# A change to a kernel

A Trainium2 kernel in raw Bass. Each change is traced through the code before it is run; then its result is given, and at the end why.

## The inputs

From the reference program:

~~~python
D_MODEL = 1024
BATCH = 1
SEQ = 1024
DEPTH = 2
DEC_BATCH = 1
DEC_SEQ = 32
PAST_LEN = 128
CHUNK = 64
N_MIXERS = 2
N_LAYERS_A = (DEPTH + 1) // 2
N_LAYERS_B = DEPTH // 2
A_HEADS = 16
A_HEAD_DIM = D_MODEL // A_HEADS
A_KV_HEADS = 4
A_GROUP = A_HEADS // A_KV_HEADS
IDX_HEADS = 8
IDX_DIM = 64
TOPK_MAX = 256
A_QBLOCK = CHUNK
A_Q_COLS = A_HEADS * A_HEAD_DIM
A_KV_COLS = A_KV_HEADS * A_HEAD_DIM
IDX_Q_COLS = IDX_HEADS * IDX_DIM
A_SPLITS = (A_Q_COLS, A_Q_COLS + A_KV_COLS, A_Q_COLS + 2 * A_KV_COLS,
            A_Q_COLS + 2 * A_KV_COLS + IDX_Q_COLS, A_Q_COLS + 2 * A_KV_COLS + IDX_Q_COLS + IDX_DIM)
A_IN_COLS = A_SPLITS[-1] + IDX_HEADS
IDX_SCALE = IDX_DIM ** -0.5 * IDX_HEADS ** -0.5
B_HEADS = 8
B_HEAD_DIM = D_MODEL // (2 * B_HEADS)
B_QBLOCK = 128
B_IN_COLS = 3 * B_HEADS * 2 * B_HEAD_DIM
D_FF = -(-8 * D_MODEL // (3 * 256)) * 256
PLE_DIM = 256
ALPHA = (2 * DEPTH) ** 0.25
BETA = (8 * DEPTH) ** -0.25
LN_EPS = 1e-5
_drawn_inputs = setup_inputs
def setup_inputs(seed: int = 0) -> dict:
    key = jax.random.key(seed)
    ks = jax.random.split(key, 24)
    n = jax.random.normal
    f32 = jnp.float32
    return {
        'x_prompt': n(ks[0], (BATCH, SEQ, D_MODEL), f32),
        'x_sample': n(ks[1], (DEC_BATCH, DEC_SEQ, D_MODEL), f32),
        'cache_a_k': n(ks[2], (N_LAYERS_A, DEC_BATCH, PAST_LEN, A_KV_HEADS, A_HEAD_DIM), f32),
        'cache_a_v': n(ks[3], (N_LAYERS_A, DEC_BATCH, PAST_LEN, A_KV_HEADS, A_HEAD_DIM), f32),
        'cache_a_kidx': n(ks[4], (N_LAYERS_A, DEC_BATCH, PAST_LEN, IDX_DIM), f32),
        'cache_b_k': n(ks[5], (N_LAYERS_B, DEC_BATCH, PAST_LEN, B_HEADS, 2 * B_HEAD_DIM), f32),
        'cache_b_v': n(ks[6], (N_LAYERS_B, DEC_BATCH, PAST_LEN, B_HEADS, 2 * B_HEAD_DIM), f32),
        'p_prompt': n(ks[7], (DEPTH, BATCH, SEQ, PLE_DIM), f32),
        'p_sample': n(ks[8], (DEPTH, DEC_BATCH, DEC_SEQ, PLE_DIM), f32),
        'a_w_in': n(ks[9], (N_LAYERS_A, D_MODEL, A_IN_COLS), f32) * D_MODEL ** -0.5,
        'a_w_out': n(ks[10], (N_LAYERS_A, A_Q_COLS, D_MODEL), f32) * (A_Q_COLS ** -0.5 * BETA),
        'b_w_in': n(ks[11], (N_LAYERS_B, D_MODEL, B_IN_COLS), f32) * D_MODEL ** -0.5,
        'b_lambda': n(ks[12], (N_LAYERS_B, 4, B_HEAD_DIM), f32) * 0.1,
        'b_subln': 1.0 + 0.02 * n(ks[13], (N_LAYERS_B, 2 * B_HEAD_DIM), f32),
        'b_w_out': n(ks[14], (N_LAYERS_B, 2 * B_HEADS * B_HEAD_DIM, D_MODEL), f32) * ((2 * B_HEADS * B_HEAD_DIM) ** -0.5 * BETA),
        'ffn_w13': n(ks[15], (DEPTH, D_MODEL, 2 * D_FF), f32) * D_MODEL ** -0.5,
        'ffn_w2': n(ks[16], (DEPTH, D_FF, D_MODEL), f32) * (D_FF ** -0.5 * BETA),
        'ple_w_proj': n(ks[17], (DEPTH, PLE_DIM, D_MODEL), f32) * (PLE_DIM ** -0.5 * BETA),
        'ple_w_gate': n(ks[18], (DEPTH, D_MODEL, D_MODEL), f32) * D_MODEL ** -0.5,
        'ln_gain': 1.0 + 0.02 * n(ks[19], (DEPTH, 2, D_MODEL), f32),
        'ln_bias': 0.02 * n(ks[20], (DEPTH, 2, D_MODEL), f32),
    }
def setup_inputs(seed=0):
    import zlib
    import numpy as np
    out = dict(_drawn_inputs(seed))
    spreads = {}
    factors = {}
    for name, (base, spread) in spreads.items():
        noise = np.random.default_rng([zlib.crc32(name.encode()), seed]).standard_normal(out[name].shape)
        drawn = base * np.exp(spread * noise) if base else spread * noise
        out[name] = __import__('jax').numpy.asarray(drawn.astype(out[name].dtype))
    for name, factor in factors.items():
        out[name] = (out[name] * factor).astype(out[name].dtype)
    return out
~~~

## The kernel

This version passes the check below. Parts that the changes do not touch are left out, as marked.

~~~python
import itertools
import math
from contextlib import ExitStack
import concourse.bass as bass
from concourse import mybir
ALU = mybir.AluOpType
ACT = mybir.ActivationFunctionType
F32 = mybir.dt.float32
F32R = mybir.dt.float32r
BF16, I16, I32 = mybir.dt.bfloat16, mybir.dt.int16, mybir.dt.int32
P = 128
D = 1024
KC = D // P
SEQ, NEW, PAST = 1024, 32, 128
TOK = SEQ + NEW
PIECES = 3
SLOTS = 6
TP = TOK // PIECES
QT = SEQ // P
SAMPLE = QT
CHUNK = 64
KV = 4
IDXH, IDXD = 8, 64
# ... lines 24 to 41 left out
QI0, KI0 = 1536, 2048
KEYCOLS = TOK + PAST
VBLK = QT + 2
VNEW, VCACHE = QT, QT + 1
# ... lines 46 to 49 left out
def logit_parts(tile):
    if tile == SAMPLE:
        return [(0, P, TOK), (P, NEW, SEQ)]
    L = keys_of(tile)
# ... lines 54 to 74 left out
def load_unit(c, sp, phase, i, u, parts, kc):
    s, n = turn(phase, i, u)
    sp.wait_ge(c.split[s], 2 * n + 2)
    for dst, src in parts:
        sp.dma_start(dst(c.w_raw[s][:, 0:kc]), src).then_inc(c.loaded[s], 32 // len(parts))
def whole(t):
# ... lines 81 to 95 left out
def piece_done(c, mm, t, sem, s):
    mm.then_inc(sem, 1) if t < PIECES - 1 else mm.then_inc(c.used[s], 1)
def await_piece(c, eng, phase, i, u, t, sem, before):
    if t < PIECES - 1:
        eng.wait_ge(sem, 2 * before + t + 1)
# ... lines 101 to 103 left out
def product(c, out, terms):
    last, n = None, 0
    for (wh, wl), (xh, xl) in terms:
        for w, x in ((wh, xh), (wh, xl), (wl, xh)):
            last = c.nc.tensor.matmul(out, w, x, start=(n == 0), stop=(n == 3 * len(terms) - 1))
            n += 1
    return last
def unit_product(c, out, s, kc, xh, xl, t, cols=P):
    return product(c, out, [((c.w_hi[s][:, k, 0:cols], c.w_lo[s][:, k, 0:cols]),
                             (xh[:, k, piece(t)], xl[:, k, piece(t)])) for k in range(kc)])
def piece(t):
    return slice(TP * t, TP * t + TP)
def bank(c, b, n=512):
    return c.psum[:, 512 * b:512 * b + n]
A_BLOCKS = {"keys": 19072, "vals": 28544, "v_col": 38944, "rows": 43168, "small": 47264, "shared": 47776}
def load_index(c):
# ... lines 120 to 126 left out
    qi = c.at("qi", [P, 4, TOK], F32, base)
    ki = c.at("ki", [P, KEYCOLS], F32, base + 16896)
    kw_nat = c.at("kiw_nat", [P, 9, 72], F32, base + 21632)
    cache = c.at("kidx_cache", [P, IDXD], F32, base + 24224)
    kw = c.at("kiw", [72, TOK], F32, A_BLOCKS["v_col"])
    c.qi, c.ki = qi, ki
    s_x = [c.sem(f"x_loaded{j}") for j in range(4)]
    s_par = c.sem("params_loaded")
    s_t, s_hi, s_lo = c.sem("x_transposed"), c.sem("x_hi_done"), c.sem("x_lo_done")
# ... lines 136 to 145 stand in the diff
        return slice(P * t, P * t + rows(t))
    def half_bank(t, b):
        n = rows(t)
        return bank(c, RING[(2 * t + b) % 4], 4 * n).rearrange("p (k t) -> p k t", k=4)
    def sync(sp):
        def x_tile(t):
# ... lines 152 to 161 stand in the diff
        weights(0)
        for t in (3, 4, 5):
# ... lines 164 to 172 left out
        sp.dma_start(cache[:, :], c.dram["cache_a_kidx"][0, 0]).then_inc(s_ca, 16)
        for u in (2, 3, 4):
            weights(u)
        for x in (0, 1):
            load_unit(c, sp, "attnA", 0, x, [(whole, w[:, :, 1024 + P * x:1024 + P * x + P])], KC)
        sp.wait_ge(s_nat, 3)
        sp.dma_start(c.dram["new_a_kidx_prompt"][0, 0].rearrange("(t p) d -> p t d", p=P),
                     kw_nat[:, 0:QT, 0:IDXD]).then_inc(s_out, 16)
        sp.dma_start(c.dram["new_a_kidx_sample"][0, 0], kw_nat[0:NEW, QT, 0:IDXD]).then_inc(s_out, 16)
    def pool(g):
        nc.gpsimd.memset(c.zeros[:, :], 0.0).then_inc(s_c, 1)
        nc.gpsimd.memset(c.ident[:, :], 0.0).then_inc(s_c, 1)
# ... lines 185 to 192 left out
        for u in range(5):
            split_unit(c, g, "index", 0, u, KC)
    def tensor(pe):
        def turn_x(t):
            n = rows(t)
            pe.wait_ge(s_x[GROUP[t]], 16 * GROUP.count(GROUP[t]))
            for b in (0, 1):
                if t >= 2:
                    pe.wait_ge(s_lo, 2 * t + b - 3)
                for k in range(4):
                    mm = nc.tensor.transpose(half_bank(t, b)[:, k], nat[0:n, t, P * (4 * b + k):P * (4 * b + k) + P],
                                             c.ident[0:n, 0:n])
                mm.then_inc(s_t, 1)
        def project(u, t):
            s = unit_ready(c, pe, "index", 0, u)
            if u == 0:
                pe.wait_ge(s_lo, (6, 12, 18)[t])
# ... lines 210 to 217 stand in the diff
        pe.wait_ge(s_c, 4)
        for t in range(4):
            turn_x(t)
        project(0, 0)
        turn_x(4)
        turn_x(5)
        project(0, 1)
# ... lines 225 to 246 stand in the diff
                act.wait_ge(s_t, 2 * t + b + 1)
# ... lines 248 to 257 stand in the diff
        for t in (6, 7, 8):
# ... lines 259 to 271 stand in the diff
        for x in range(8):
            for m in (0, 1):
                head = 4 * (2 * (x // 4) + m) + x % 4
                nc.vector.memset(c.q_scale[64 * m:64 * m + 64, x:x + 1], -0.125 * 2.0 ** ((head + 1) / 2))
        for t in range(9):
            for b in (0, 1):
                v.wait_ge(s_hi, 2 * t + b + 1)
                nc.vector.tensor_tensor(c.x_lo[:, 4 * b:4 * b + 4, tokens(t)], half_bank(t, b),
                                        c.x_hi[:, 4 * b:4 * b + 4, tokens(t)].bitcast(F32), ALU.subtract).then_inc(s_lo, 1)
        v.wait_ge(s_c, 5)
        nc.vector.scalar_tensor_tensor(out=c.dist[:, :], in0=c.dist[:, :], scalar=-1.0, in1=c.dist[:, :],
                                       op0=ALU.mult, op1=ALU.max).then_inc(s_c, 1)
        v.wait_ge(s_par, 80)
        for m in (0, 1):
            nc.vector.tensor_tensor_reduce(lamp[:, :], lam[:, P * m:P * m + 64], lam[:, P * m + 64:P * m + P],
                                           1.0, 0.0, ALU.mult, ALU.add, lsum[:, m:m + 1]).then_inc(s_l, 1)
# ... lines 288 to 291 left out
        nc.vector.tensor_scalar(c.rms_gain[:, :], c.params[:, 64:65], 1.0 - LAMBDA_INIT, None,
                                ALU.mult).then_inc(s_lo, 1)
        for t in range(PIECES):
            v.wait_ge(s_kw, t + 1)
            for m in (0, 1):
                nc.vector.tensor_copy(ki[64 * m:64 * m + 64, piece(t)], kw[0:64, piece(t)]).then_inc(s_k, 1)
        v.wait_ge(s_nt, 3)
        nc.vector.tensor_copy(kw_nat[:, 0:7, :], bank(c, 6, 504).rearrange("p (t n) -> p t n", n=72)).then_inc(s_nat, 1)
        nc.vector.tensor_copy(kw_nat[:, 7, :], bank(c, 7, 72)).then_inc(s_nat, 1)
        nc.vector.tensor_copy(kw_nat[0:NEW, 8, :], c.psum[0:NEW, 512 * 7 + 72:512 * 7 + 144]).then_inc(s_nat, 1)
        v.wait_ge(s_nat, 3)
        nc.vector.tensor_scalar(c.idx_w[:, 0:QT, :], kw_nat[:, 0:QT, 64:72], IDX_SCALE, None, ALU.mult).then_inc(s_nat, 1)
        nc.vector.tensor_scalar(c.idx_w[0:NEW, QT, :], kw_nat[0:NEW, QT, 64:72], IDX_SCALE, None,
                                ALU.mult).then_inc(s_nat, 1)
        v.wait_ge(s_l, 3)
# ... lines 307 to 320 stand in the diff
        v.wait_ge(s_nat, 5)
    c.keys_ready, c.banks_read, c.inputs_read, c.constants_set = keys_ready, banks_read, inputs_read, constants_set
    c.kidx_stored = lambda eng: eng.wait_ge(s_out, 32)
    return sync, pool, tensor, scalar, vector
def mixer_a(c):
    nc = c.nc
    name = "attnA"
    keys = c.at("keysA", [P, 2, KEYCOLS], F32, A_BLOCKS["keys"])
    vals = c.at("valsA", [P, VBLK, KV, 65], F32, A_BLOCKS["vals"])
    v_col = c.at("v_colA", [P, TOK], F32, A_BLOCKS["v_col"])
# ... lines 331 to 344 left out
    bits = level[:, :].bitcast(I32)
    bound = c.psum[:, 512:518]
# ... lines 347 to 353 stand in the diff
    queries = c.o_col
    S = lambda n: c.sem(n + "A")
    s_dot, s_relu, s_acc, s_top = c.sem("dots"), c.sem("relu_done"), c.sem("scores_added"), c.sem("top_steps")
    s_level, s_signs, s_flip, s_mask = S("level_set"), S("signs_counted"), S("scores_flipped"), S("mask_steps")
    s_piece, s_drained, s_rt, s_rows = S("pieces"), S("pieces_read"), S("rows_transposed"), S("rows_read")
    s_ones, s_cache, s_kout, s_vout = S("ones_set"), S("cache_loaded"), [S("k_rows_stored0"), S("k_rows_stored1")], S("v_rows_stored")
    s_logit, s_read, s_exp = S("logits"), S("logits_read"), S("exp_done")
    s_tr, s_cpa, s_cpv, s_pv = S("probs_transposed"), S("probsT_act"), S("probsT_dve"), S("outputs")
# ... lines 362 to 368 left out
    subs = [(n, t, part) for n in range(12) for t in range(PIECES) for part in range(3)]
    cells = [(t, ch, part) for t in (7, 6, 5, 4, 3, 2, SAMPLE) for ch in range(4)
# ... lines 371 to 378 stand in the diff
    ranked = list(range(2, QT))
    slope = lambda c2, m, h: 2.0 ** (-(4 * (2 * c2 + m) + h + 1) / 2)
# ... lines 381 to 384 left out
        at = P * (QT - 1 - t) if t < QT else SEQ - 2 * P
# ... lines 386 to 388 left out
    def key_parts(t):
        if t == SAMPLE:
            return [(0, P, TOK), (P, NEW, SEQ)]
        L = keys_of(t)
# ... lines 393 to 395 left out
    def cell_keys(x):
        t, _, part = cells[x]
        if t == SAMPLE:
            return PAST + NEW, [(0, P, TOK), (P, NEW, SEQ)]
# ... lines 400 to 406 stand in the diff
        c2, j, i = p // 4, p // 2 % 2, p % 2
        return t, c2, j, i
# ... lines 409 to 411 left out
    def turns(g):
        gs = groups(g // 8)
        return [(m, j) for m in (0, 1) for j in range(len(gs))]
    turns_before, act_before, dve_before = [0], [0], [0]
    for g in range(STEPS):
        n = len(turns(g))
# ... lines 418 to 423 stand in the diff
        return (range(0, 4), range(4, 8), (QT,))[r]
    def sync(sp):
        def weights(n):
# ... lines 427 to 432 left out
            else:
                at = (1024 if kind == "K" else 1280) + P * x
                parts = [(whole, w[:, :, at:at + P])]
            load_unit(c, sp, name, *unit(n), parts, KC)
        def k_out(x, r):
            k = 3 * x + r
            sp.wait_ge(s_rows, row_order.index((x, r)) + 1)
# ... lines 440 to 467 left out
            split_unit(c, g, name, *unit(n), KC)
    def tensor(pe):
# ... lines 470 to 477 stand in the diff
                    rows = slice(64 * m, 64 * m + 64)
                    mm = nc.tensor.matmul(cell_bank(x, m, n, a, size), c.qi[rows, ch, q:q + n],
                                          c.ki[rows, key:key + size], start=True, stop=True)
                    if a == parts[-1][0]:
                        mm.then_inc(s_dot, 1)
# ... lines 483 to 491 stand in the diff
                mm = nc.tensor.matmul(o, x[s][:, k, :], y[:, k, piece(t)], start=(j == 0), stop=(j == 23))
            if part == 2:
                piece_done(c, mm, t, s_piece, s)
            if (n, t, part) in ROWS_AFTER:
                turn_rows(*ROWS_AFTER[(n, t, part)])
        def turn_rows(n, r):
            k = row_order.index((n, r))
            kind, x = UNITS[n]
            pe.wait_ge(s_drained, 3 * n + (2, 3, 3)[r])
# ... lines 501 to 503 left out
            for j, t in enumerate(row_tiles(r)):
                cols = height(t)
                src = keys[:, x, P * t:P * t + cols] if kind == "K" else v_col[:, P * t:P * t + cols]
# ... lines 507 to 511 left out
        def logits(g):
# ... lines 513 to 517 left out
            for a, size, key in parts:
                for m in (0, 1):
                    rows = slice(64 * m, 64 * m + 64)
                    mm = nc.tensor.matmul(c.psum[0:n, 1024 * m + a:1024 * m + a + size],
                                          queries[rows, 4 * c2 + 2 * i + j, q:q + n], keys[rows, c2, key:key + size],
                                          start=True, stop=True)
                    if a == parts[-1][0]:
                        mm.then_inc(s_logit, 1)
# ... lines 526 to 535 stand in the diff
                                         c.ident[0:n, 0:n])
            mm.then_inc(s_tr, 1)
        def multiply(g, k):
            t, c2, jj, i = heads(g)
            n = height(t)
            m, j = turns(g)[k]
# ... lines 542 to 550 left out
            for x, blk in enumerate(gs[j]):
                size = NEW if blk == VNEW else P
                mm = nc.tensor.matmul(c.psum[0:n, at:at + 65], pt[0:size, k, x, 0:n], vals[0:size, blk, 2 * c2 + m, :],
                                      start=(j == 0 and x == 0), stop=(j == len(gs) - 1 and x == len(gs[j]) - 1))
            mm.then_inc(s_pv, 1)
        def turn_outputs(grp):
            t = grp // 4
            n = height(t)
            pe.wait_ge(s_norm, grp + 1)
            for m in (0, 1):
# ... lines 561 to 584 stand in the diff
                    turn_over(g - 2, k + 2)
            if g >= 4 and g % 2 == 0:
                turn_outputs((g - 4) // 2)
    def scalar(act):
        def drain(n, t):
# ... lines 590 to 596 stand in the diff
                ins = nc.scalar.activation(v_col[:, piece(t)], src, ACT.Copy)
            else:
                c2, h = x // 4, x % 4
                ins = nc.scalar.activation(queries[:, 4 * c2 + 2 * (h % 2) + h // 2, piece(t)], src, ACT.Copy,
                                           scale=c.q_scale[:, x:x + 1])
            ins.then_inc(s_drained, 1)
        def rows(n, r):
            kind, x = UNITS[n]
            k = row_order.index((n, r))
# ... lines 606 to 619 left out
            else:
                ins = nc.scalar.activation(vals[0:NEW, VNEW, 2 * x:2 * x + 2, 0:64],
                                           b[0:NEW, 0:P].rearrange("p (h d) -> p h d", h=2), ACT.Copy)
            ins.then_inc(s_rows, 1)
        def after(sub):
            n, t, part = sub
            if part == 2:
                drain(n, t)
            if sub in ROWS_AFTER:
                rows(*ROWS_AFTER[sub])
# ... lines 630 to 633 left out
            nc.scalar.activation(prob[0:n, sl, m, 0:L], prob[0:n, sl, m, 0:L], ACT.Exp,
                                 bias=lowest[0:n, 2 * sl + m:2 * sl + m + 1], scale=-1.0).then_inc(s_exp, 1)
        def copy_turned(g, k):
# ... lines 637 to 642 stand in the diff
                nc.scalar.activation(pt[0:NEW, k, 1, 0:NEW], b[0:NEW, 1, 0:NEW], ACT.Copy).then_inc(s_cpa, 1)
            else:
                e = len(groups(t)[j])
                nc.scalar.activation(pt[:, k, 0:e, :], b[:, 0:e], ACT.Copy).then_inc(s_cpa, 1)
        def take_output(grp):
# ... lines 648 to 651 left out
            src = bank(c, 6 + grp % 2, 2 * P).rearrange("p (m q) -> p m q", m=2)[:, :, 0:n]
            dst = c.o_col[:, 4 * c2:4 * c2 + 4, P * t:P * t + n].rearrange("p (m j) q -> p m j q", j=2)[:, :, j]
            nc.scalar.activation(dst, src, ACT.Copy).then_inc(s_oe, 1)
# ... lines 655 to 664 stand in the diff
        act.wait_ge(s_flip, 1)
# ... lines 666 to 671 stand in the diff
        for b in range(31):
            act.wait_ge(s_level, b + 1)
# ... lines 674 to 678 left out
            for sub in in_pass(b):
                after(sub)
        for g in range(STEPS + 3):
            n = len(turns(g - 2)) if 2 <= g < STEPS + 2 else 0
# ... lines 683 to 687 left out
                copy_turned(g - 2, 2)
            if g < STEPS:
# ... lines 690 to 695 stand in the diff
        for t in (0, 1):
            nc.vector.tensor_copy(score(t), dist_of(t)).then_inc(s_top, 1)
# ... lines 698 to 701 left out
        for x, (t, ch, part) in enumerate(cells):
            n, L, size = height(t), keys_of(t), cell_keys(x)[0]
            sums = score(t)[:, 512 * part:512 * part + size]
            for m in (0, 1):
                h = 2 * ch + m
                if m == 0:
# ... lines 708 to 717 stand in the diff
                nc.vector.memset(score(t)[0:64, L - CHUNK:L], BARRED).then_inc(s_flip if t == ON_ACT[0] else s_top, 1)
                done += t != ON_ACT[0]
# ... lines 720 to 735 left out
        nc.vector.tensor_scalar(sign[:, :], above[:, :], 2.0, -1.0, ALU.mult, ALU.add).then_inc(s_flip, 1)
# ... lines 737 to 745 left out
        for t in ON_DVE:
            nc.vector.tensor_scalar(score(t), score(t), sign[:, t - 2:t - 1], None, ALU.mult).then_inc(s_top, 1)
        done += ND
        v.wait_ge(s_top, done)
        v.sem_inc(s_level, 1)
        for b in range(31):
# ... lines 752 to 760 left out
            nc.vector.tensor_scalar(level_bits[:, :], missed[:, :], 0.0, float(2 ** bit), ALU.is_lt,
                                    ALU.mult).then_inc(s_top, 1)
            v.wait_ge(s_top, done + 2)
            nc.vector.scalar_tensor_tensor(out=bits, in0=level_bits[:, :], scalar=2 ** bit // 2, in1=bits,
                                           op0=ALU.bitwise_or, op1=ALU.bitwise_xor).then_inc(s_level, 1)
            done += 2
            v.wait_ge(s_level, b + 2)
        nc.vector.tensor_scalar(level[:, ND:6], level[:, ND:6], -1.0, None, ALU.mult).then_inc(s_top, 1)
        v.wait_ge(s_top, done + 1)
        nc.vector.scalar_tensor_tensor(out=level[:, :], in0=level[:, :], scalar=TINY, in1=level[:, :], op0=ALU.is_ge,
                                       op1=ALU.mult).then_inc(s_mask, 1)
# ... lines 772 to 774 left out
        def settle():
# ... lines 776 to 778 left out
            nc.vector.tensor_scalar(above[:, a], level[:, a], 1.25 * 2.0 ** -24, None, ALU.mult).then_inc(s_mask, 1)
# ... lines 780 to 792 left out
            nc.vector.tensor_tensor(above[:, a], above[:, a], missed[:, a], ALU.mult).then_inc(s_mask, 1)
# ... lines 794 to 797 left out
        def masking(t):
# ... lines 799 to 803 left out
            nc.vector.tensor_scalar(y, y, level[:, j:j + 1], sign[:, j:j + 1], ALU.subtract, ALU.mult).then_inc(s_mask, 1)
# ... lines 805 to 821 left out
            nc.vector.scalar_tensor_tensor(out=tied, in0=order, scalar=count[:, j:j + 1], in1=tied, op0=ALU.is_gt,
                                           op1=ALU.mult).then_inc(s_mask, 1)
# ... lines 824 to 835 left out
        def mask_sample():
# ... lines 837 to 846 left out
            nc.vector.tensor_scalar(y, y, TAKEN_BELOW, BIG, ALU.is_ge, ALU.mult).then_inc(s_mask, 1)
# ... lines 848 to 852 left out
        def read_logits(g, m):
# ... lines 854 to 856 left out
            nc.vector.tensor_tensor_reduce(prob[0:n, sl, m, 0:L], c.psum[0:n, 1024 * m:1024 * m + L], score(t),
                                           slope(c2, m, 2 * j + i), -LOWEST, ALU.add, ALU.min,
                                           lowest[0:n, 2 * sl + m:2 * sl + m + 1]).then_inc(s_read, 1)
        def copy_turned(g, k):
# ... lines 861 to 866 stand in the diff
                nc.vector.tensor_copy(pt[0:NEW, k, 1, 0:NEW], b[0:NEW, 1, 0:NEW]).then_inc(s_cpv, 1)
            else:
                e = len(groups(t)[j])
                nc.vector.tensor_copy(pt[:, k, 0:e, :], b[:, 0:e]).then_inc(s_cpv, 1)
        def scale_outputs(grp):
            n = height(grp // 4)
            v.wait_ge(s_pv, turns_before[2 * grp + 2])
# ... lines 874 to 877 left out
            nc.vector.tensor_tensor(o_nat[0:n, grp % 2].rearrange("p m i d -> p (m i) d"), o[:, :, 0:64],
                                    inv.to_broadcast([n, 4, 64]), ALU.mult).then_inc(s_norm, 1)
        c.kidx_stored(v)
# ... lines 881 to 910 left out
def attention_b(c):
    nc = c.nc
    at = 0
# ... lines 914 to 931 left out
    late = c.late
    assert at <= SAMPLE_OUT
    assert c.base + at <= c.end, (c.base + at, c.end)
    S = lambda n: c.sem(n + "B")
    s_piece, s_col, s_hi, s_drained = S("pieces"), S("columns_copied"), S("pieces_hi"), S("pieces_read")
# ... lines 937 to 945 left out
    V, K, Q = 0, 1, 2
# ... lines 947 to 962 left out
    def piece_bank(h, u, t):
        return ROWS if h == 0 and u == K else MAIN
# ... lines 965 to 983 left out
        at = ((2 * D, D, 0)[u]) + P * h
# ... lines 985 to 1019 left out
    def tensor(pe):
        def first_bank_read(u, t):
# ... lines 1022 to 1027 left out
            elif u == K:
                pe.wait_ge(s_drained, t)
            elif t == 0:
                pe.wait_ge(s_col, columns_to(0, V, 2))
            else:
                pe.wait_ge(s_drained, 3 + t)
        def bank_read(h, n):
            if n < 3:
                pe.wait_ge(s_col, 6 * h + n + 1)
            else:
                pe.wait_ge(s_drained, 6 * h + n - 2)
        def project(h, u, t):
            s = unit_ready(c, pe, name, *unit(h, u))
            n = 3 * u + t
            b = piece_bank(h, u, t)
            if h == 0:
                first_bank_read(u, t)
            elif n == 0:
                bank_read(h - 1, 8)
            else:
                bank_read(h, n - 1)
            if h == 0:
                late.x_ready(pe, (3, 6, 9)[t])
            last = unit_product(c, bank(c, b, TP), s, KC, c.x_hi, c.x_lo, t)
            piece_done(c, last, t, s_piece, s)
        def turn_rows(h, r):
# ... lines 1054 to 1059 left out
            else:
                pe.wait_ge(s_drained, 3)
# ... lines 1062 to 1074 left out
        def logits(g):
            h, t = divmod(g, 9)
            q, hb = first_query(t), h % 2
            pe.wait_ge(s_drained, 6 * h + (4 if t < 2 else 5 if t < 5 else 6))
# ... lines 1079 to 1150 left out
    def scalar(act):
        def project(h, u, t):
            piece_ready(act, h, u, t)
            src = bank(c, piece_bank(h, u, t), TP)
            if u == V:
                nc.scalar.activation(col[:, piece(t)], src, ACT.Copy).then_inc(s_col, 1)
            elif u == K:
                nc.scalar.activation(k_hi[:, h % 2, piece(t)], src, ACT.Copy).then_inc(s_hi, 1)
                nc.scalar.activation(column(h, u)[:, piece(t)], src, ACT.Copy).then_inc(s_col, 1)
            else:
                if h == 0 and t == 0:
                    late.rows_stored(act)
                nc.scalar.activation(q_hi[:, piece(t)], src, ACT.Copy, scale=-0.125 / slope(h)).then_inc(s_hi, 1)
        def rows(h, r):
# ... lines 1165 to 1170 left out
            if r < 2:
                nc.scalar.activation(vals[:, h % 2, 4 * r:4 * r + 4, :], b.rearrange("p (t d) -> p t d", t=4),
                                     ACT.Copy).then_inc(s_rows, 1)
            else:
                nc.scalar.activation(vals[0:NEW, h % 2, VNEW, :], b[0:NEW, 0:P], ACT.Copy).then_inc(s_rows, 1)
# ... lines 1176 to 1180 left out
        def copy_turned(g):
# ... lines 1182 to 1184 left out
            for j, gr in enumerate(groups(t)):
                act.wait_ge(s_tr, groups_before[g] + j + 1)
                b = bank(c, 4 + j).rearrange("p (x q) -> p x q", x=4)
                if t == SAMPLE:
                    nc.scalar.activation(pt[:, 0, 0, :], b[:, 0], ACT.Copy)
                    nc.scalar.activation(pt[0:NEW, 0, 1, :], b[0:NEW, 1], ACT.Copy).then_inc(s_pt, 1)
                else:
                    nc.scalar.activation(pt[:, j, 0:len(gr), :], b[:, 0:len(gr)], ACT.Copy).then_inc(s_pt, 1)
# ... lines 1193 to 1198 left out
        def take_output(g):
# ... lines 1200 to 1202 left out
            src = bank(c, 4)[P - n:P, 0:P]
# ... lines 1204 to 1243 left out
    def vector(v):
        def project(h, u, t):
            if u == V:
                return
            v.wait_ge(s_hi, 6 * h + 3 * (u - 1) + t + 1)
            src = bank(c, piece_bank(h, u, t), TP)
            if u == K:
                v.wait_ge(s_col, columns_to(h, K, t))
                nc.vector.tensor_tensor(k_lo[:, h % 2, piece(t)], src, k_hi[:, h % 2, piece(t)].bitcast(F32),
                                        ALU.subtract).then_inc(s_drained, 1)
            else:
                nc.vector.scalar_tensor_tensor(out=q_lo[:, piece(t)], in0=src, scalar=-0.125 / slope(h),
                                               in1=q_hi[:, piece(t)].bitcast(F32), op0=ALU.mult,
                                               op1=ALU.subtract).then_inc(s_drained, 1)
        def rows(h, r):
# ... lines 1259 to 1267 left out
            else:
                nc.vector.tensor_copy(k_hi[:, h % 2, TOK:KEYCOLS], b[:, P:2 * P]).then_inc(s_chi, 1)
# ... lines 1270 to 1342 left out
def out_norm(c, kind):
# ... lines 1344 to 1355 left out
    part, mv, coef = c.at("ln_part" + kind, [P, 2, 6], F32, 77824), c.at("ln_mv" + kind, [P, 2], F32, 77888), \
        c.at("ln_coef" + kind, [P, 4], F32, 77920)
    S = lambda n: c.shared_sem("out_" + n)
# ... lines 1359 to 1381 left out
    def sync(sp):
# ... lines 1383 to 1395 left out
        for t in range(T):
# ... lines 1397 to 1400 left out
            if A:
                src = c.x_rows[P * t:P * t + P, :] if t < QT else c.dram["x_sample"][0]
            else:
                src = resid[tokens(t), :]
# ... lines 1405 to 1596 left out
def ffn_norm(c, layer):
# ... lines 1598 to 1607 left out
    part = c.at("ln_part" + tag, [P, 2, 2, 6], F32, 84224)
    mv, coef = c.at("ln_mv" + tag, [P, 2, 2], F32, 84352), c.at("ln_coef" + tag, [P, 2, 4], F32, 84384)
    S = lambda n: c.shared_sem("ffn_" + n)
    s_pn, s_pt, s_ph, s_pl = S("p_loaded"), S("p_transposed"), S("p_hi_done"), S("p_lo_done")
    s_gp, s_sg, s_pp, s_t, s_acc = S("gate_pieces"), S("gate_done"), S("ple_pieces"), S("gated"), S("ple_added")
# ... lines 1613 to 1618 left out
    N = lambda n: c.shared_sem("norm_" + n)
# ... lines 1620 to 1622 left out
    s_out = [N(f"x_rows_stored{j}") for j in range(3)]
# ... lines 1624 to 1634 left out
    L = PAIRS - 1
    G_BANK, U_BANK, D_BANKS = 6, 7, (2, 3, 7)
    BANKS = (6, 7, 2, 3, 4, 5, 0, 1)
    def at(b, n=512):
        return bank(c, BANKS[b], n)
# ... lines 1640 to 1659 left out
        before = (None, 0, 1, 2, 3, None, 4, 5, 6)[t]
# ... lines 1661 to 1731 left out
        late = c.late = Core()
        late.turn, late.back, late.stats, late.root, late.coefs = turn_rows, turn_back, stats, root, coefs
        late.normal, late.gained, late.high, late.low, late.rows_stored = normal, gained, high, low, rows_stored
        late.outputs_summed = lambda eng: eng.wait_ge(s_da, added(2, KC - 1))
        late.rows_scaled = lambda eng: eng.wait_ge(s_x, b_x + T)
        late.gate_read = lambda eng: eng.wait_ge(s_si, b_si + 3 + last_count(1, 2))
        late.x_ready = lambda eng, n: eng.wait_ge(s_lo, n)
# ... lines 1739 to 1804 left out
    def tensor(pe):
# ... lines 1806 to 1858 left out
        with pe.Fori(0, L) as i:
            for j in (0, 1):
                s = unit_ready(c, pe, fn, i, 2 * j)
                for t in range(PIECES):
# ... lines 1863 to 1865 left out
                    last = unit_product(c, at(t, TP), s, KC, c.x_hi, c.x_lo, t)
                    piece_done(c, last, t, s_g, s)
                s = unit_ready(c, pe, fn, i, 2 * j + 1)
                for t in range(PIECES):
# ... lines 1870 to 1874 left out
                    last = unit_product(c, at(3 + t, TP), s, KC, c.x_hi, c.x_lo, t)
# ... lines 1876 to 2174 left out
def program(nc, drams):
    with ExitStack() as ctx:
# ... lines 2177 to 2179 left out
        c.sem = lambda n: ctx.enter_context(nc.semaphore(n))
# ... lines 2181 to 2186 left out
        def sb(n, shape, dt=F32):
            return ctx.enter_context(nc.sbuf_tensor(n, shape, dt))
        c.x_rows = c.dram["x_prompt"].rearrange("b t d -> (b t) d")
        c.psum = ctx.enter_context(nc.psum_tensor("psum", [P, 8 * 512], F32))
        c.x_hi, c.x_lo = sb("x_hi", [P, KC, TOK], F32R), sb("x_lo", [P, KC, TOK], F32R)
        c.o_col = sb("o_col", [P, KC, TOK])
# ... lines 2193 to 2195 left out
        c.zeros, c.ident = sb("zeros", [P, 1]), sb("ident", [P, P])
# ... lines 2197 to 2203 left out
        c.at = lambda n, shape, dt, off: nc.alloc_sbuf_tensor_at(n, shape, dt, offset=c.base + off)
# ... lines 2205 to 2278 left out
~~~

## The check

Each version is built for the chip and then run in the instruction-level simulator with its race detector on. The run must end, and the outputs must be finite and agree with the reference within bounds. A version can fail by a data race, a semaphore race, a deadlock, NaN or inf, wrong values, a read of memory that it has not written, or a refusal by the build. The simulator fills memory that was never written with NaN and refuses most reads of bytes that still belong to an earlier tile.

## Change 1, to the kernel above

~~~diff
--- before.py
+++ after.py
@@ -136,10 +136,12 @@
     s_c, s_l = c.sem("const_steps"), c.sem("lambda_steps")
     s_p, s_q, s_k = c.sem("idx_pieces"), c.sem("idx_queries_copied"), c.sem("idx_keys_copied")
     s_kw, s_nt, s_nat = c.sem("kiw_copied"), c.sem("kiw_transposed"), c.sem("kiw_nat_done")
-    s_ca, s_out = c.sem("kidx_cache_loaded"), c.sem("kidx_stored")
+    s_ca, s_out, s_kc = c.sem("kidx_cache_loaded"), c.sem("kidx_stored"), c.sem("idx_cache_keys_copied")
     w = c.dram["a_w_in"][0].rearrange("(k p) n -> p k n", p=P)
     GROUP = (0, 1, 1, 2, 2, 2, 3, 3, 3)
     RING = (4, 5, 6, 7)
+    KIW = 3
+    query_unit = lambda u: u - (u > KIW)
     def rows(t):
         return P if t < QT else NEW
     def tokens(t):
@@ -152,10 +154,11 @@
             src = c.x_rows[tokens(t), :] if t < QT else c.dram["x_sample"][0]
             sp.dma_start(nat[0:rows(t), t], src).then_inc(s_x[GROUP[t]], 16)
         def weights(u):
-            if u < 4:
-                load_unit(c, sp, "index", 0, u, [(whole, w[:, :, QI0 + P * u:QI0 + P * u + P])], KC)
-            else:
-                load_unit(c, sp, "index", 0, 4, [(lambda t: t[:, :, 0:72], w[:, :, KI0:KI0 + 72])], KC)
+            if u != KIW:
+                at = QI0 + P * query_unit(u)
+                load_unit(c, sp, "index", 0, u, [(whole, w[:, :, at:at + P])], KC)
+            else:
+                load_unit(c, sp, "index", 0, u, [(lambda t: t[:, :, 0:72], w[:, :, KI0:KI0 + 72])], KC)
         x_tile(0)
         x_tile(1)
         x_tile(2)
@@ -210,8 +213,8 @@
             elif u >= 2:
                 pe.wait_ge(s_q, 3 * (u - 2) + t + 1)
             b = 3 * (u % 2) + t
-            last = unit_product(c, bank(c, b, TP) if u < 4 else c.psum[0:72, 512 * b:512 * b + TP], s, KC,
-                                c.x_hi, c.x_lo, t, P if u < 4 else 72)
+            n = P if u != KIW else 72
+            last = unit_product(c, c.psum[0:n, 512 * b:512 * b + TP], s, KC, c.x_hi, c.x_lo, t, n)
             piece_done(c, last, t, s_p, s)
         for s in range(SLOTS):
             pe.sem_inc(c.used[s], 1)
@@ -225,22 +228,25 @@
         for t in (6, 7, 8):
             turn_x(t)
         project(0, 2)
-        for u in range(1, 5):
+        for u in range(1, KIW + 1):
             for t in range(PIECES):
                 project(u, t)
+        project(4, 0)
         pe.wait_ge(s_par, 80)
         nc.tensor.transpose(bank(c, 6)[:, 0:66], par[:, :], c.ident[0:66, 0:66]).then_inc(s_t, 1)
         pe.wait_ge(s_ca, 16)
-        pe.wait_ge(s_q, 12)
-        nc.tensor.transpose(c.psum[0:64, 512 * 3:512 * 3 + P], cache[:, :], c.ident[:, :]).then_inc(s_nt, 1)
+        nc.tensor.transpose(c.psum[0:64, 512 * 7 + 256:512 * 7 + 256 + P], cache[:, :], c.ident[:, :]).then_inc(s_nt, 1)
+        project(4, 1)
         pe.wait_ge(s_kw, 3)
         pe.wait_ge(s_lo, 19)
+        pe.wait_ge(s_kc, 2)
         for t in range(9):
             b, at = (6, t) if t < 7 else (7, t - 7)
             q, n = P * t, P if t < QT else NEW
             mm = nc.tensor.transpose(bank(c, b)[0:n, 72 * at:72 * at + 72], kw[:, q:q + n], c.ident[0:72, 0:72])
             if t in (6, 8):
                 mm.then_inc(s_nt, 1)
+        project(4, 2)
     def scalar(act):
         def x_high(t):
             for b in (0, 1):
@@ -248,10 +254,11 @@
                 nc.scalar.activation(c.x_hi[:, 4 * b:4 * b + 4, tokens(t)], half_bank(t, b), ACT.Copy).then_inc(s_hi, 1)
         def drain(u, t):
             await_piece(c, act, "index", 0, u, t, s_p, u)
-            if u < 4:
-                nc.scalar.activation(qi[:, u, piece(t)], bank(c, 3 * (u % 2) + t, TP), ACT.Copy).then_inc(s_q, 1)
-            else:
-                nc.scalar.activation(kw[:, piece(t)], c.psum[0:72, 512 * t:512 * t + TP], ACT.Copy).then_inc(s_kw, 1)
+            b = 3 * (u % 2) + t
+            if u != KIW:
+                nc.scalar.activation(qi[:, query_unit(u), piece(t)], bank(c, b, TP), ACT.Copy).then_inc(s_q, 1)
+            else:
+                nc.scalar.activation(kw[:, piece(t)], c.psum[0:72, 512 * b:512 * b + TP], ACT.Copy).then_inc(s_kw, 1)
         for t in range(6):
             x_high(t)
         drain(0, 0)
@@ -259,13 +266,16 @@
             x_high(t)
         drain(0, 1)
         drain(0, 2)
-        for u in range(1, 5):
+        for u in range(1, KIW + 1):
             for t in range(PIECES):
                 drain(u, t)
+        drain(4, 0)
         act.wait_ge(s_nt, 1)
         for m in (0, 1):
-            nc.scalar.activation(ki[64 * m:64 * m + 64, TOK:KEYCOLS], c.psum[0:64, 512 * 3:512 * 3 + P],
-                                 ACT.Copy).then_inc(s_k, 1)
+            nc.scalar.activation(ki[64 * m:64 * m + 64, TOK:KEYCOLS], c.psum[0:64, 512 * 7 + 256:512 * 7 + 256 + P],
+                                 ACT.Copy).then_inc(s_kc, 1)
+        drain(4, 1)
+        drain(4, 2)
         act.wait_ge(s_l, 2)
         nc.scalar.activation(lsum[:, 2:4], lsum[:, 0:2], ACT.Exp).then_inc(s_l, 1)
     def vector(v):
@@ -307,14 +317,16 @@
         nc.vector.tensor_tensor(c.neg_lam[:, :], lsum[:, 3:4], lsum[:, 2:3], ALU.subtract).then_inc(s_l, 1)
         v.wait_ge(s_l, 4)
         nc.vector.tensor_scalar(c.neg_lam[:, :], c.neg_lam[:, :], -LAMBDA_INIT, None, ALU.add).then_inc(s_l, 1)
-    def keys_ready(pe):
-        pe.wait_ge(s_q, 12)
-        pe.wait_ge(s_k, 8)
+    def keys_ready(pe, x):
+        if x == 0:
+            pe.wait_ge(s_kc, 2)
+            pe.wait_ge(s_k, 6)
+        pe.wait_ge(s_q, 11 + x)
     def banks_read(pe):
         pe.wait_ge(s_nat, 3)
     def inputs_read(sp):
         sp.wait_ge(s_nt, 3)
-        sp.wait_ge(s_k, 8)
+        sp.wait_ge(s_k, 6)
         sp.wait_ge(s_l, 4)
     def constants_set(v):
         v.wait_ge(s_c, 6)
@@ -347,7 +359,8 @@
     level_bits = c.psum[:, 520:526].bitcast(I32)
     assert small <= A_BLOCKS["shared"]
     sh = A_BLOCKS["shared"]
-    relu = [c.at(f"relu{j}", [P, 2, 512], F32, sh + 24480 + 4096 * j) for j in (0, 1)]
+    o_flat = c.o_col[:, :, :].rearrange("p k t -> p (k t)")
+    relu = [o_flat[:, 5 * TOK + 1024 * j:5 * TOK + 1024 * j + 1024].rearrange("p (m k) -> p m k", m=2) for j in range(3)]
     junk = {t: c.at(f"junk{t}", [P, keys_of(t)], BF16, sh + 2048 * (t - 2)) for t in range(2, QT)}
     prob = c.at("probA", [P, 3, 2, SEQ], F32, sh)
     pt = c.at("ptA", [P, 4, 4, P], F32, sh + 24576)
@@ -371,8 +384,17 @@
              for part in range(2 if 4 <= t < SAMPLE else 1)]
     sub_after = {x: n for n, x in enumerate((*range(1, 32, 3), *range(32, len(cells), 2)))}
     FIRST = len(sub_after)
-    LEFT = len(subs) - FIRST
-    in_pass = lambda b: subs[FIRST + LEFT * b // 31:FIRST + LEFT * (b + 1) // 31]
+    BESIDE = (2, 2, 2, 1, 1, 1)
+    LEFT = len(subs) - FIRST - sum(BESIDE)
+    late = subs[FIRST + LEFT:]
+    beside = lambda g: late[sum(BESIDE[:g]):sum(BESIDE[:g + 1])]
+    EARLY = -(-FIRST // 3)
+    bank_of = [6 if q < EARLY else (4, 5, 6)[(q - EARLY) % 3] if q < 33 else (1, 3, 1)[q - 33] for q in range(36)]
+    reader_of = [max([p + 1 for p in range(q) if bank_of[p] == bank_of[q]], default=0) for q in range(36)]
+    piece_bank = lambda q: bank(c, bank_of[q], TP)
+    BETWEEN = 3
+    between = subs[FIRST:FIRST + BETWEEN]
+    in_pass = lambda b: subs[FIRST + BETWEEN + (LEFT - BETWEEN) * b // 31:FIRST + BETWEEN + (LEFT - BETWEEN) * (b + 1) // 31]
     ON_ACT = (6, 7)
     ON_DVE = (2, 3, 4, 5)
     NA, ND = len(ON_ACT), len(ON_DVE)
@@ -400,7 +422,7 @@
         size = min(512, keys_of(t) - 512 * part)
         return size, [(0, size, 512 * part)]
     def cell_bank(x, m, n, a, size):
-        at = 512 * (2 * (x % 2) + m) + a
+        at = 512 * (2 * (x % 3) + m) + a
         return c.psum[0:n, at:at + size]
     def heads(g):
         t, p = divmod(g, 8)
@@ -418,6 +440,8 @@
         turns_before.append(turns_before[-1] + n)
         act_before.append(act_before[-1] + n // 2)
         dve_before.append(dve_before[-1] + n // 2)
+    def buffer_read(g, k):
+        return turns_before[g - 1] + min(k + 1, len(turns(g - 1))) if g else 0
     def unit(n):
         return n // 2, n % 2
     def row_tiles(r):
@@ -470,8 +494,8 @@
         def dots(x):
             t, ch, part = cells[x]
             q, n = P * t, height(t)
-            if x >= 2:
-                pe.wait_ge(s_relu, x - 1)
+            if x >= 3:
+                pe.wait_ge(s_relu, x - 2)
             parts = cell_keys(x)[1]
             for a, size, key in parts:
                 for m in (0, 1):
@@ -483,9 +507,13 @@
         def project(n, t, part):
             s = unit_ready(c, pe, name, *unit(n))
             q = 3 * n + t
-            if part == 0 and q >= 3:
-                pe.wait_ge(s_drained, q - 2)
-            o = bank(c, 4 + q % 3, TP)
+            if part == 0 and q == 33:
+                pe.wait_ge(s_level, 32)
+            if part == 0 and q == EARLY:
+                pe.wait_ge(s_relu, len(cells))
+            if part == 0 and reader_of[q]:
+                pe.wait_ge(s_drained, reader_of[q])
+            o = piece_bank(q)
             terms = [(x, y, k) for k in range(KC) for x, y in ((c.w_hi, c.x_hi), (c.w_hi, c.x_lo), (c.w_lo, c.x_hi))]
             for j in range(8 * part, 8 * part + 8):
                 x, y, k = terms[j]
@@ -526,10 +554,7 @@
         def turn_over(g, k):
             t, n = g // 8, height(g // 8)
             m, j = turns(g)[k]
-            seq = turns_before[g] + k
             pe.wait_ge(s_exp, 2 * g + m + 1)
-            if seq >= 2:
-                pe.wait_ge(s_pv, seq - 1)
             for x, blk in enumerate(groups(t)[j]):
                 key, size = P * (4 * j + x), NEW if blk == VNEW else P
                 mm = nc.tensor.transpose(bank(c, 4 + k % 2)[0:size, P * x:P * x + n], prob[0:n, g % 3, m, key:key + size],
@@ -561,24 +586,29 @@
                 mm = nc.tensor.transpose(bank(c, 6 + grp % 2)[:, P * m:P * m + n],
                                          o_nat[0:n, grp % 2, m].rearrange("p i d -> p (i d)"), c.ident[0:n, 0:n])
             mm.then_inc(s_ot, 1)
-        c.keys_ready(pe)
         for x in range(len(cells)):
+            if x < 2:
+                c.keys_ready(pe, x)
             dots(x)
             if x == min(sub_after):
                 c.banks_read(pe)
             if x in sub_after:
                 project(*subs[sub_after[x]])
-        for sub in subs[FIRST:]:
+        for sub in subs[FIRST:FIRST + LEFT]:
             project(*sub)
-        pe.wait_ge(s_drained, 36)
+        pe.wait_ge(s_drained, 33)
         pe.wait_ge(s_rows, 12)
         pe.wait_ge(s_ones, 1)
         for g in range(STEPS + 3):
             n = len(turns(g - 2)) if 2 <= g < STEPS + 2 else 0
             for k in range(min(2, n)):
                 turn_over(g - 2, k)
+            if g == 7:
+                pe.wait_ge(s_drained, 36)
             if g < STEPS:
                 logits(g)
+            for sub in beside(g):
+                project(*sub)
             for k in range(n):
                 multiply(g - 2, k)
                 if k + 2 < n:
@@ -590,7 +620,7 @@
             kind, x = UNITS[n]
             q = 3 * n + t
             await_piece(c, act, name, *unit(n), t, s_piece, n)
-            src = bank(c, 4 + q % 3, TP)
+            src = piece_bank(q)
             if kind == "K":
                 ins = nc.scalar.activation(keys[:, x, piece(t)], src, ACT.Copy)
             elif kind == "V":
@@ -637,6 +667,8 @@
             t = g // 8
             m, j = turns(g)[k]
             act.wait_ge(s_tr, turns_before[g] + k + 1)
+            if g:
+                act.wait_ge(s_pv, buffer_read(g, k))
             b = bank(c, 4 + k % 2).rearrange("p (x q) -> p x q", x=4)
             if t == SAMPLE:
                 nc.scalar.activation(pt[:, k, 0, 0:NEW], b[:, 0, 0:NEW], ACT.Copy)
@@ -655,10 +687,10 @@
         for x, (t, ch, part) in enumerate(cells):
             n, size = height(t), cell_keys(x)[0]
             act.wait_ge(s_dot, 2 * x + 2)
-            if x >= 2:
-                act.wait_ge(s_acc, 2 * x - 2)
+            if x >= 3:
+                act.wait_ge(s_acc, 2 * x - 4)
             src = cell_bank(x, 0, n, 0, 1024).rearrange("p (m k) -> p m k", m=2)
-            nc.scalar.activation(relu[x % 2][0:n, :, 0:size], src[:, :, 0:size], ACT.Relu).then_inc(s_relu, 1)
+            nc.scalar.activation(relu[x % 3][0:n, :, 0:size], src[:, :, 0:size], ACT.Relu).then_inc(s_relu, 1)
             if x in sub_after:
                 after(subs[sub_after[x]])
         act.wait_ge(s_acc, 2 * len(cells))
@@ -666,6 +698,8 @@
         for t in ON_ACT:
             nc.scalar.activation(junk[t][:, :], score(t), ACT.Sign,
                                  accum_out=count[:, t - 2:t - 1]).then_inc(s_signs, 1)
+        for sub in between:
+            after(sub)
         act.wait_ge(s_flip, 2)
         for t in ON_ACT:
             nc.scalar.activation(score(t), score(t), ACT.Copy, scale=sign[:, t - 2:t - 1]).then_inc(s_signs, 1)
@@ -690,6 +724,8 @@
                 exps(g, 0)
             if g >= 4 and g % 2 == 0:
                 take_output((g - 4) // 2)
+            for sub in beside(g):
+                after(sub)
     def vector(v):
         c.constants_set(v)
         nc.vector.memset(vals[:, :, :, 64:65], 1.0).then_inc(s_ones, 1)
@@ -708,10 +744,10 @@
                     v.wait_ge(s_relu, x + 1)
                 weight = c.idx_w[0:n, t, h:h + 1]
                 if h == 0:
-                    nc.vector.tensor_scalar(sums, relu[x % 2][0:n, 0, 0:size], weight, None, ALU.mult).then_inc(s_acc, 1)
+                    nc.vector.tensor_scalar(sums, relu[x % 3][0:n, 0, 0:size], weight, None, ALU.mult).then_inc(s_acc, 1)
                 else:
                     v.wait_ge(s_acc, 2 * x + m - (2 if m == 0 and parts_of(t) == 2 else 0))
-                    nc.vector.scalar_tensor_tensor(out=sums, in0=relu[x % 2][0:n, m, 0:size], scalar=weight, in1=sums,
+                    nc.vector.scalar_tensor_tensor(out=sums, in0=relu[x % 3][0:n, m, 0:size], scalar=weight, in1=sums,
                                                    op0=ALU.mult, op1=ALU.add).then_inc(s_acc, 1)
             if ch == 3 and part == parts_of(t) - 1 and t < QT:
                 v.wait_ge(s_acc, 2 * x + 2)
@@ -861,6 +897,8 @@
             t = g // 8
             m, j = turns(g)[k]
             v.wait_ge(s_tr, turns_before[g] + k + 1)
+            if g:
+                v.wait_ge(s_pv, buffer_read(g, k))
             b = bank(c, 4 + k % 2).rearrange("p (x q) -> p x q", x=4)
             if t == SAMPLE:
                 nc.vector.tensor_copy(pt[:, k, 0, 0:NEW], b[:, 0, 0:NEW])
~~~

### Trace

1. Hunks in order.
- Index setup: new semaphore `s_kc`; `KIW = 3`, so unit order is q0, q1, q2, kiw, q3.
- `weights`, index `project` and `drain`: unit 3 takes 72 columns and writes partitions 0:72 of banks 3..5; unit 4 is a query unit in banks 0..2.
- PE tail: the cache transpose moves from bank 3 to bank 7, columns 256..383; unit 4's pieces are interleaved.
- ACT tail: cache keys signal `s_kc`, not `s_k`.
- `keys_ready(pe, x)` and `inputs_read`: new counts.
- `relu`: three buffers inside `o_col`.
- Projections: `BESIDE`, `bank_of`, `reader_of`, `between`, `in_pass`.
- Cells: three bank pairs (banks 0..5).
- `turn_over` loses its `s_pv` wait; both `copy_turned` functions gain one.
- The last nine sub-projections run inside steps 0..5, in banks 1 and 3.

2. Index banks. Does any unit overwrite an undrained piece? `pe.wait_ge(s_q, 3 * (u - 2) + t + 1)`: u=3 waits 4..6 (unit 1, banks 3..5); u=4 waits 7..9 (unit 2, banks 0..2). kiw adds nothing to `s_q`, and no later unit counts on it. Final `s_q` is 12, as before. `await_piece` uses `before = u`, matching the two increments per unit of `s_p`.

3. Cache transpose in bank 7. Earlier ring users were read by `s_lo` 18, which `project(0, 2)` waited on. ACT reads after `s_nt` 1 and increments `s_kc`; PE waits `s_kc` 2 before writing kw columns 0..143 of that bank. DVE reads bank 7 only after `s_nt` 3. ACT reaches the cache copy after `drain(4, 0)`, whose product PE issued earlier, so no cycle.

4. `s_k` now comes only from DVE: 3 pieces × 2 halves = 6. `inputs_read` waits 6; the ACT cache copy is still behind it, because `s_nt` 3 comes after PE's wait for `s_kc` 2. Consistent.

5. First cells. With SEQ+NEW, TOK = 1056 and TP = 352. Cell 0 (t=7, ch 0) writes banks 0 and 1, holding q3 pieces 0 and 1; `s_q` ≥ 11 = 9 + 2 covers them. Cell 1 writes banks 2 and 3: `s_q` 12 covers bank 2, and PE's `s_kw` 3 covers bank 3. Cell 2 writes banks 4 and 5, the other kiw pieces, under the same `s_kw` 3. Channel 3 is first read at x=6, after `s_q` 12.

6. Cell ring. Cell 3 reuses cell 0's banks: `s_relu` ≥ 1. ACT at x=3 waits `s_acc` ≥ 2, both reads of cell 0. At x=20: `s_relu` ≥ 18 and `s_acc` ≥ 36, meaning cells through 17. At x=43: 41 and 82, through cell 40. Counts are exact.

7. `relu` storage. Flat columns 5280..8351 of 8448 fit: chunks 5, 6 and part of 7. Could a query drain hit it? Only units 0 and 1 are drained beside the cells. After the loop ACT waits `s_acc` 88 before the remaining drains. The layout is float32, two 512-column halves; legal for ACT and DVE.

8. Projection banks. There are 44 cells; 11 + 6 subs ride beside them, FIRST = 17, EARLY = 6. Pieces 0..5 use bank 6, and cells never touch it; the first waits through `banks_read`. Piece 6 takes bank 4 after `s_relu` 44, which also frees bank 5 for piece 7. Piece 8 (bank 6) waits 6 drains; piece 9 (bank 4) waits 7; piece 32 is in bank 6. Sums: LEFT = 108 − 17 − 9 = 82; `between` is 17..19; `in_pass` runs 20..98; `late` is 99..107. No sub is lost or doubled, and PE's `s_drained` 33 is met at sub 98.

9. Late pieces. Steps take 2,2,2,1,1,1 subs. Piece 33 (bank 1) ends at step 1, piece 34 (bank 3) at step 2, piece 35 (bank 1) starts at step 3 after `s_drained` 34, which ACT supplies at its step 1. Do logits share these banks? They use `1024 * m + a`; for t=0 that is banks 0 and 2 only. Banks 1 and 3 come in at t=4, g=32, long after g=7's wait for 36.

10. Are step 0..6 queries ready? Unit 11, taken as query x=7 (the `UNITS` list is left out), drains to chunk 4+2+1 = 7. `4 * c2 + 2 * i + j` equals 7 only at p=7, and the wait for 36 stands before `logits(7)`. Steps 5 and 6 read chunks 6 and 5, from earlier units.

11. Bank 1 also holds `bound` and `level_bits`. Piece 33 waits `s_level` 32 = one initial increment + 31 passes, so it follows the loop's last printed DVE write. Does `settle` read `bound` afterwards? Most of its body is left out; the printed lines use only `level`, `above` and `missed`. No conflict can be shown, and the level wait is placed at the loop's end.

12. Removed `s_pv` wait: bank 4 + k%2. `turn_over(g, k + 2)` follows `multiply(g, k)`, which consumes the copied `pt[k]`; turns 0 and 1 follow every multiply of the step before. Multiply's own copy waits are among omitted lines, but its input is exactly that copy. PE order therefore protects both banks.

13. `pt` reuse: a copy (g, k) waits `turns_before[g - 1] + min(k + 1, len)`. For g=1, two turns per step: 1 and 2. At g=33, four turns before: k=3 waits all four. At the sample's first step, with two turns after four, k=0 and k=1 wait the matching multiplies; slots 2 and 3 are unused. Matmuls complete in program order, as the Trainium skill's TensorE page on matmul and the clock gate states, so the count covers older steps. PE issues those multiplies without needing the later copies: no cycle.

14. Accumulation across steps. Pieces 33..35 stay open over several steps while other groups run in banks 0, 2 and 4..7. On the Trainium skill's PSUM page a first matmul clears bits only in its own 2 KiB bank; none of the printed interleaved groups starts in bank 1 or 3 meanwhile.

15. Forecast. No fault follows from the printed lines. The riskiest access is piece 33 writing bank 1 at step 0; `pe.wait_ge(s_level, 32)` closes it, with the residual doubt of a later `bound` read in the omitted lines, which would be a data race. The version should pass.

Verdict before the run: it passes the check (chance of passing: 77 in 100).

### Result

The version passed the check. It also gave the right result on a Trainium2 chip.

## Why change 1 passed

A near version failed with a semaphore race:

~~~text
SemaphoreRace: PE (I-1993) waits for semaphore $131 idx_keys_copied >= 2, which can be met by Activation (I-14433) (incremented it to 1), Activation (I-14434) (incremented it to 2) and also by DVE (I-17359) (incremented it to 3), DVE (I-17360) (incremented it to 4), DVE (I-17362) (incremented it to 5), DVE (I-17363) (incremented it to 6), DVE (I-17365) (incremented it to 7), DVE (I-17366) (incremented it to 8): on hardware the wait may pass after either.
~~~

From that version to this one:

~~~diff
--- before.py
+++ after.py
@@ -137,5 +137,5 @@
     s_p, s_q, s_k = c.sem("idx_pieces"), c.sem("idx_queries_copied"), c.sem("idx_keys_copied")
     s_kw, s_nt, s_nat = c.sem("kiw_copied"), c.sem("kiw_transposed"), c.sem("kiw_nat_done")
-    s_ca, s_out = c.sem("kidx_cache_loaded"), c.sem("kidx_stored")
+    s_ca, s_out, s_kc = c.sem("kidx_cache_loaded"), c.sem("kidx_stored"), c.sem("idx_cache_keys_copied")
     w = c.dram["a_w_in"][0].rearrange("(k p) n -> p k n", p=P)
     GROUP = (0, 1, 1, 2, 2, 2, 3, 3, 3)
@@ -240,5 +240,5 @@
         pe.wait_ge(s_kw, 3)
         pe.wait_ge(s_lo, 19)
-        pe.wait_ge(s_k, 2)
+        pe.wait_ge(s_kc, 2)
         for t in range(9):
             b, at = (6, t) if t < 7 else (7, t - 7)
@@ -274,5 +274,5 @@
         for m in (0, 1):
             nc.scalar.activation(ki[64 * m:64 * m + 64, TOK:KEYCOLS], c.psum[0:64, 512 * 7 + 256:512 * 7 + 256 + P],
-                                 ACT.Copy).then_inc(s_k, 1)
+                                 ACT.Copy).then_inc(s_kc, 1)
         drain(4, 1)
         drain(4, 2)
@@ -318,12 +318,14 @@
         v.wait_ge(s_l, 4)
         nc.vector.tensor_scalar(c.neg_lam[:, :], c.neg_lam[:, :], -LAMBDA_INIT, None, ALU.add).then_inc(s_l, 1)
-    def keys_ready(pe):
-        pe.wait_ge(s_k, 8)
-        pe.wait_ge(s_q, 12)
+    def keys_ready(pe, x):
+        if x == 0:
+            pe.wait_ge(s_kc, 2)
+            pe.wait_ge(s_k, 6)
+        pe.wait_ge(s_q, 11 + x)
     def banks_read(pe):
         pe.wait_ge(s_nat, 3)
     def inputs_read(sp):
         sp.wait_ge(s_nt, 3)
-        sp.wait_ge(s_k, 8)
+        sp.wait_ge(s_k, 6)
         sp.wait_ge(s_l, 4)
     def constants_set(v):
@@ -585,6 +587,7 @@
                                          o_nat[0:n, grp % 2, m].rearrange("p i d -> p (i d)"), c.ident[0:n, 0:n])
             mm.then_inc(s_ot, 1)
-        c.keys_ready(pe)
         for x in range(len(cells)):
+            if x < 2:
+                c.keys_ready(pe, x)
             dots(x)
             if x == min(sub_after):
~~~

The easiest place to break was bank 7. The cache transpose fills columns 256..383 there, ACT reads them, and PE then writes columns 0..143 of the same bank with the key transposes. `pe.wait_ge(s_kc, 2)` holds PE back. Only ACT's two cache-key copies increment `s_kc`, so the value 2 means both reads are finished.

The near version waited for 2 on `s_k`, which ACT raised twice and DVE six times. Beyond DVE's own earlier work, its copies wait on `v.wait_ge(s_kw, t + 1)`, not on ACT's cache copies, and ACT gives all three `s_kw` increments before `drain(4, 0)` and the cache copies. DVE can therefore supply the 2 first. The message names this: `idx_keys_copied >= 2`, met by Activation I-14433 and I-14434 or by DVE from I-17359 on.

The rule, from the message: a wait must not be satisfiable by increments other than those it means, unless they are ordered after the wait or after those increments. The old `s_k` wait for 8 was safe because 8 is the sum of all increments. The split keeps totals: `s_kc` 2 and `s_k` 6.

Had the near wait passed early, PE could write bank 7 while ACT read it. The Trainium skill's PSUM page calls that a collision even at disjoint columns. No chip run of the near version is shown.

The trace in hindsight. The forecast was right. Steps 3 and 4 decided it: `s_kc` 2 orders ACT's bank 7 reads before PE's writes, and `s_k` has DVE alone, 3 × 2 = 6. Recounted: 44 cells, FIRST 17, EARLY 6, LEFT 82, subs 20..98 in the passes, `relu` columns 5280..8351, `s_level` 32, and the `s_drained` waits 33, 34 and 36 all hold.

Step 15 ranked piece 33's write to bank 1 as the riskiest access; the near version's fault was at the bank 7 wait instead. Step 10 rested on the left-out `UNITS`, step 11 on unseen parts of `settle`, step 12 on unseen waits in `multiply`. The checker's pass settles step 11's doubt of a later `bound` read for the checker; the chip run gave the right result.

To carry over. When a change adds a wait below the total of a semaphore that two engines increment, check whether the other engine's increments, alone or mixed with the intended ones, can reach the value before the intended ones are all in; a wait for the full total does not have this weakness.
